# A change to a kernel

A Trainium2 kernel in Tile for eight cores. Each change is traced through the code before it is run; then its result is given, and at the end why.

## The inputs

From the reference program:

~~~python
D_MODEL = 1024
BATCH = 1
SEQ = 512
DEPTH = 1
ATTN_HEAD_DIM = 64
ATTN_WIDTH = D_MODEL // 2
ATTN_HEADS = ATTN_WIDTH // ATTN_HEAD_DIM
GLA_HEADS = 4
GLA_VAL_WIDTH = D_MODEL // 2
GLA_KEY_WIDTH = GLA_VAL_WIDTH // 2
GLA_DK = GLA_KEY_WIDTH // GLA_HEADS
GLA_DV = GLA_VAL_WIDTH // GLA_HEADS
GLA_GATE_RANK = 16
GLA_TAU = 16.0
GLA_CHUNK = 64
MIX_WIDTH = ATTN_WIDTH + GLA_VAL_WIDTH
IN_SPLITS = (ATTN_WIDTH, ATTN_WIDTH, ATTN_WIDTH,
             GLA_KEY_WIDTH, GLA_KEY_WIDTH, GLA_VAL_WIDTH, GLA_VAL_WIDTH, 2 * GLA_GATE_RANK)
IN_WIDTH = sum(IN_SPLITS)
DILATED_BRANCHES = ((128, 1), (512, 4), (2048, 16))
HALF_SPAN = 64
T5_BUCKETS = 32
T5_MAX_DISTANCE = 1024
NEG_INF = -1e30
N_EXPERTS = 32
TOP_K = 4
D_FF = D_MODEL
SWIGLU_LIMIT = 7.0
SWIGLU_ALPHA = 1.702
MOE_BLOCK = 128
NORM_EPS = 1e-5
kernel_name = "hybrid_dilated_attn_gla_moe_encoder"
_drawn_inputs = setup_float32
def setup_float32(seed: int = 0) -> dict:
    key = jax.random.key(0)
    ks = jax.random.split(key, 20)
    f32 = jnp.float32
    nrm = lambda k, shape, s: jax.random.normal(k, shape, f32) * s
    return {
        "x": nrm(ks[0], (BATCH, SEQ, D_MODEL), 1.0),
        "norm1_g": 1.0 + nrm(ks[1], (DEPTH, D_MODEL), 0.02),
        "w_in": nrm(ks[2], (DEPTH, D_MODEL, IN_WIDTH), D_MODEL ** -0.5),
        "rel_bias": nrm(ks[3], (T5_BUCKETS, ATTN_HEADS), 0.5),
        "gla_wg_fwd": nrm(ks[4], (DEPTH, GLA_GATE_RANK, GLA_KEY_WIDTH), GLA_GATE_RANK ** -0.5),
        "gla_bg_fwd": nrm(ks[5], (DEPTH, GLA_KEY_WIDTH), 0.1),
        "gla_wg_bwd": nrm(ks[6], (DEPTH, GLA_GATE_RANK, GLA_KEY_WIDTH), GLA_GATE_RANK ** -0.5),
        "gla_bg_bwd": nrm(ks[7], (DEPTH, GLA_KEY_WIDTH), 0.1),
        "gla_norm_g": 1.0 + nrm(ks[8], (DEPTH, GLA_VAL_WIDTH), 0.02),
        "w_out": nrm(ks[9], (DEPTH, MIX_WIDTH, D_MODEL), MIX_WIDTH ** -0.5),
        "norm2_g": 1.0 + nrm(ks[10], (DEPTH, D_MODEL), 0.02),
        "router_w": nrm(ks[11], (DEPTH, D_MODEL, N_EXPERTS), D_MODEL ** -0.5),
        "router_b": nrm(ks[12], (DEPTH, N_EXPERTS), 0.01),
        "moe_w1": nrm(ks[13], (DEPTH, N_EXPERTS, D_MODEL, 2 * D_FF), D_MODEL ** -0.5),
        "moe_b1": nrm(ks[14], (DEPTH, N_EXPERTS, 2 * D_FF), 0.01),
        "moe_w2": nrm(ks[15], (DEPTH, N_EXPERTS, D_FF, D_MODEL), D_FF ** -0.5),
        "moe_b2": nrm(ks[16], (DEPTH, N_EXPERTS, D_MODEL), 0.01),
        "final_g": 1.0 + nrm(ks[17], (D_MODEL,), 0.02),
    }
def setup_float32(seed=0):
    import zlib
    import numpy as np
    out = dict(_drawn_inputs(seed))
    spreads = {}
    factors = {'moe_b1': 8.0, 'moe_b2': 8.0, 'final_g': 2.874}
    for name, (base, spread) in spreads.items():
        noise = np.random.default_rng([zlib.crc32(name.encode()), seed]).standard_normal(out[name].shape)
        drawn = base * np.exp(spread * noise) if base else spread * noise
        out[name] = __import__('jax').numpy.asarray(drawn.astype(out[name].dtype))
    for name, factor in factors.items():
        out[name] = (out[name] * factor).astype(out[name].dtype)
    return out
def setup_inputs():
    return {k: jnp.asarray(v).astype(jnp.bfloat16) for k, v in setup_float32(0).items()}
~~~

## The kernel

This version passes the check below. Lines that stand in the diff are not repeated here, as marked.

~~~python
import numpy as np
import ml_dtypes
import concourse.bass as bass
from concourse import mybir
BF = mybir.dt.bfloat16
F = mybir.dt.float32
U16 = mybir.dt.uint16
U32 = mybir.dt.uint32
R = mybir.dt.float32r
ACT = mybir.ActivationFunctionType
ALU = mybir.AluOpType
AX = mybir.AxisListType
# ... lines 13 to 18 stand in the diff
    return {
        "rel_bias": (None, S8),
        "w_out": (None, None, S8),
        "router_w": (None, S8, None),
        "moe_w1": (None, S8, None, None),
        "moe_b1": (None, S8, None),
        "moe_w2": (None, S8, None, None),
        "moe_b2": (None, S8, None),
        "final_g": (S8,),
        "gla_norm_g": (None, S8),
        "gla_wg_fwd": (None, None, ("core_a", "core_b")),
        "gla_bg_fwd": (None, ("core_a", "core_b")),
        "gla_wg_bwd": (None, None, ("core_a", "core_b")),
        "gla_bg_bwd": (None, ("core_a", "core_b")),
    }
def _t5_bucket(rel):
    nb, max_exact = 16, 8
    n = np.abs(rel)
    large = max_exact + (np.log(np.maximum(n, 1).astype(np.float32) / max_exact)
                         / np.log(1024 / max_exact) * (nb - max_exact)).astype(np.int32)
    large = np.minimum(large, nb - 1)
    return (np.where(rel > 0, nb, 0) + np.where(n < max_exact, n, large)).astype(np.int32)
def _consts():
    bf = ml_dtypes.bfloat16
    i = np.arange(128)
    ident = np.eye(128)
    anti = np.eye(128)[::-1]
    tri = (i[:, None] < i[None, :]).astype(np.float64)
    ones = np.ones((128, 128))
    mf = (i[None, :] >= i[:, None]).astype(np.float64)
    mb = (i[None, :] <= i[:, None]).astype(np.float64)
    blob = np.concatenate([ident, anti, tri, ones, ident * 0.125, mf, mb], 1).astype(bf)
    delta = np.arange(1024) - 511
    cnt = ((np.abs(delta) <= 64).astype(int) + ((delta % 4 == 0) & (np.abs(delta) <= 256))
           + (delta % 16 == 0))
    cnt[1023] = 0
    oh = np.zeros((34, 1024), np.float64)
    oh[_t5_bucket(delta), np.arange(1024)] = 1.0
    oh[:, 1023] = 0
    ln = np.log(np.maximum(cnt, 1))
    hi = ln.astype(bf).astype(np.float64)
    lo = ln - hi
    hi[cnt == 0] = -1e30
    lo[cnt == 0] = 0
    oh[32], oh[33] = hi, lo
    eg = np.arange(32, dtype=np.float32).reshape(8, 4)
    return blob, oh.astype(bf), eg
def bc(ap, axis, n):
    a = ap.unsqueeze(axis)
    s = list(a.shape)
    s[axis] = n
    return a.to_broadcast(s)
def kernel(tc, ins, outs):
    nc = tc.nc
    out = outs[0]
    blob_np, oh_np, eg_np = _consts()
    c_blob = nc.inline_tensor(blob_np, "cblob")
    c_oh = nc.inline_tensor(oh_np, "coh")
# ... lines 77 to 83 stand in the diff
    psp = tc.alloc_tile_pool(name="ps", bufs=8, space=bass.MemoryType.PSUM)
    drp = tc.alloc_tile_pool(name="dr", bufs=1, space=bass.MemoryType.DRAM)
    def psf():
        return psp.tile([128, 512], F, name="ps", tag="ps")
    def psb():
        return psp.tile([128, 1024], BF, name="ps", tag="ps")
    w1d, w2d = ins["moe_w1"][0], ins["moe_w2"][0]
    wq = []
    def load_unit(e, u):
        t = wtp.tile([128, 8, 1024], BF, name="wt", tag="wt")
        src = w2d[e] if u == 2 else w1d[e][:, u * 1024:(u + 1) * 1024]
        src = src.rearrange("(k p) c -> p k c", p=128)
        for k in range(0, 8, 2):
            d = nc.sync.dma_start(out=t[:, k:k + 2, :], in_=src[:, k:k + 2, :])
            if len(wq) >= 3:
                tc.add_manual_dep(d.ins, wq[-3].ins.name, mybir.DependencyInfo(
                    mybir.DependencyClass.Sync, mybir.DependencyReason.DATA), reason="pace")
# ... lines 101 to 125 stand in the diff
            (448, 2112 + spid * 64 - (spid % 2) * 128), (512, 2048 + spid * 64)]
# ... lines 127 to 132 stand in the diff
    P.dma_start(out=wg[16:32, 64:128], in_=ins["gla_wg_bwd"][0])
    bgb = pre.tile([128, 1], BF, name="bgb")
    P.dma_start(out=bgb[0:64, :], in_=ins["gla_bg_fwd"][0].unsqueeze(1))
# ... lines 136 to 164 stand in the diff
    PT = WC[:, 1536:3584].rearrange("p (j c) -> p j c", j=4)
# ... lines 166 to 192 stand in the diff
    rwb = pre.tile([128, 32], BF, name="rwb")
    g2ob = pre.tile([128, 1], BF, name="g2ob")
    rbb = pre.tile([128, 32], BF, name="rbb")
    egt = pre.tile([128, 4], F, name="egt")
    b1r = pre.tile([32, 256], BF, name="b1r")
    b2 = cp.tile([1, 4, 1024], BF, name="b2")
    fg = cp.tile([128, 128], BF, name="fg")
    units = [[None] * 3 for _ in range(4)]
    units[0][0] = load_unit(0, 0)
    Q = nc.sync
    Q.dma_start(out=wo[0:64], in_=wod[0:512].rearrange("(r p) c -> p r c", p=64))
    Q.dma_start(out=wo[64:128], in_=wod[512:1024].rearrange("(r p) c -> p r c", p=64))
    Q.dma_start(out=xc[:], in_=xd[:, :, bass.ds(spid * 128, 128)])
    Q.dma_start(out=rwb[:], in_=ins["router_w"][0])
    Q.dma_start(out=g2ob[:], in_=ins["norm2_g"][0, bass.ds(spid * 128, 128)].unsqueeze(1))
    Q.dma_start(out=rbb[:], in_=ins["router_b"][0].partition_broadcast(128))
    Q.dma_start(out=egt[:], in_=c_eg[bass.ds(spid, 1), :].rearrange("o c -> (o c)").partition_broadcast(128))
    Q.dma_start(out=b1r[:], in_=ins["moe_b1"][0].rearrange("e (f c) -> (e f) c", c=256))
    Q.dma_start(out=b2[:], in_=ins["moe_b2"][0].unsqueeze(0))
# ... lines 212 to 324 stand in the diff
                 start=True, stop=True)
    St = pre.tile([128, 4, 128], R, name="St")
    P.memset(St[0:64, 0, :].bitcast(F), 0.0)
# ... lines 328 to 408 stand in the diff
        r1, r2 = cc.sems
        n2 = cc.remote_dma_broadcast_einops(lgg[:], pay[:], remote_sem=r2, repeat="R p c -> S p R c")
        n1 = cc.remote_dma_broadcast_einops(x2g[:], x2b[:], remote_sem=r1, repeat="R p c -> S p R c")
# ... lines 412 to 469 stand in the diff
        xgT = mp.tile([128, 8, CAP], BF, name="xgT")
        for hf in range(2):
            p = psf()
            for r4 in range(4):
                r = hf * 4 + r4
                for a in range(4):
                    T.matmul(p[:, r4 * CAP:(r4 + 1) * CAP], x2g[:, r, a * 128:(a + 1) * 128],
# ... lines 477 to 482 stand in the diff
        S.copy(CT[:, e, :], cpz[0:CAP, 0:512])
        act = mp.tile([128, 8, CAP], BF, name="act")
        for hf in range(2):
            w1 = units[e][hf]
            pg_, pl_ = psf(), psf()
            for f in range(4):
                for p, o in ((pg_, 0), (pl_, 1)):
                    for k in range(8):
                        T.matmul(p[:, f * CAP:(f + 1) * CAP], w1[:, k, f * 256 + o:f * 256 + 256:2],
                                 xgT[:, k, :], start=(k == 0), stop=(k == 7))
            bi = e * 8 + hf * 4
            v3 = lambda p: p[:, 0:4 * CAP].rearrange("p (f c) -> p f c", f=4)
            g1 = mp.tile([128, 4, CAP], BF, name="g1")
            V.tensor_tensor(g1[:], v3(pg_), bc(b1t[:, 0, bi:bi + 4], 2, CAP), ALU.add)
            V.tensor_scalar(g1[:], g1[:], 7.0, None, ALU.min)
            sg = mp.tile([128, 4, CAP], BF, name="sg")
            S.activation(sg[:], g1[:], ACT.Sigmoid, scale=1.702)
            ul = mp.tile([128, 4, CAP], BF, name="ul")
            V.tensor_tensor(ul[:], v3(pl_), bc(b1t[:, 1, bi:bi + 4], 2, CAP), ALU.add)
            V.tensor_scalar(ul[:], ul[:], -6.0, 8.0, ALU.max, ALU.min)
            V.tensor_tensor(ul[:], ul[:], g1[:], ALU.mult)
            V.tensor_tensor(act[:, hf * 4:hf * 4 + 4, :], ul[:], sg[:], ALU.mult)
        nxt = {0: [(2, 1), (2, 2), (3, 0)], 1: [(3, 1), (3, 2)]}.get(e, [])
        w2 = units[e][2]
        for c in range(2):
            p = psf()
            T.matmul(p[0:CAP, :], ones[0:1, 0:CAP], b2[:, e, c * 512:(c + 1) * 512], start=True, stop=False)
            for f in range(8):
                T.matmul(p[0:CAP, :], act[:, f, :], w2[:, f, c * 512:(c + 1) * 512], start=False, stop=(f == 7))
            S.copy(ys[:, e, c * 512:(c + 1) * 512], p[0:CAP, :])
        for (ee, u) in nxt:
            units[ee][u] = load_unit(ee, u)
    big = wtp.tile([128, 8, 1024], BF, name="wt", tag="wt")
    pt = big[:, 0:4, :].rearrange("p s (a c) -> p (s a c)", a=4).rearrange("p (s a c) -> p s a c", s=8, a=4)
    rc = big[:, 4:8, :].rearrange("p s c -> p (s c)").rearrange("p (s c) -> p s c", s=8)
# ... lines 518 to 527 stand in the diff
        n = cc.remote_dma_broadcast_einops(rc, big[:, 0:4, :].rearrange("p s c -> p (s c)").rearrange("p (s c) -> p s c", s=8),
                                           remote_sem=recv, rearrange="R p S c -> S p R c")
        cc.wait_inc(recv, n, acquire=[rc])
# ... lines 531 to 536 stand in the diff
        sq3 = mp.tile([128, 128], BF, name="sq3")
        S.activation(sq3[:], zp[:, a * 128:(a + 1) * 128], ACT.Square, accum_out=ssz[:, a:a + 1])
    V.tensor_copy(zt[:, 512:516], ssz[:])
    V.tensor_tensor(zt[:, 516:520], ssz[:], zt[:, 512:516], ALU.subtract)
    V.tensor_tensor(zt[:, 0:512].rearrange("p (a c) -> p a c", a=4), zp[:].rearrange("p (a c) -> p a c", a=4),
                    bc(fg[:], 1, 4), ALU.mult)
    big2 = wtp.tile([128, 8, 1024], BF, name="wt", tag="wt")
    zgt = mp.tile([128, 8, 520], BF, name="zgt", bufs=1)
    with tc.collective(replica_groups=G8, shared_outs=[zgt[:]], sems=1) as cc:
        (recv,) = cc.sems
        n = cc.remote_dma_broadcast_einops(zgt[:], zt[:], remote_sem=recv, repeat="R p c -> S p R c")
        cc.wait_inc(recv, n, acquire=[zgt[:]])
    st = mp.tile([128, 4], F, name="st", bufs=1)
    V.tensor_reduce(st[:], zgt[:, :, 512:520].rearrange("p r (h a) -> p a r h", h=2), AX.XY, ALU.add)
    V.tensor_scalar(st[:], st[:], 1.0 / 1024, EPS, ALU.mult, ALU.add)
    P.tensor_tensor(st[:], st[:], mhalf[:], ALU.pow)
    od = out[0].rearrange("(a p) d -> p a d", p=128)
    for a in range(4):
        V.tensor_scalar(big2[:, a, :].rearrange("p (r c) -> p r c", r=8), zgt[:, :, a * 128:(a + 1) * 128],
                        st[:, a:a + 1], None, ALU.mult)
        nc.sync.dma_start(out=od[:, a, :], in_=big2[:, a, :])
    mp.release()
    drp.release()
    psp.release()
    b8.release()
    cp.release()
    wtp.release()
~~~

## The check

Each version is built for the chip and then run in the instruction-level simulator with its race detector on. The run must end, and the outputs must be finite and agree with the reference within bounds. A version can fail by a data race, a semaphore race, a deadlock, NaN or inf, wrong values, a read of memory that it has not written, or a refusal by the build. The simulator fills memory that was never written with NaN and refuses most reads of bytes that still belong to an earlier tile. Tile gives a tile its slot at its first write; tiles of one tag take their slots in the order in which the code first writes them, while other ready work may be reordered; a deadlock over slots is found when the kernel is built. The race detector takes semaphore waits and drains, with what follows from them, as order. Queue order serves between TensorE's matmuls and transposes, except in the row-tile case below; on another engine it does not order a compute instruction's write after an earlier compute instruction's read, whatever the distance. It also counts as data races, when nothing orders them, two engines on one PSUM bank and 32-partition quadrant, reads included; two matmuls from different row tiles of one tiling mode into one bank and quadrant; and two Pool instructions in which different Q7 cores both read or both write the same 16 partitions, the cores being counted from each operand's start partition. A wait on an engine's compute instruction covers its earlier compute instructions. Most reads of SBUF or PSUM bytes last written under another tensor's name are refused, padding included.

## Change 1, to the kernel above

~~~diff
--- before.py
+++ after.py
@@ -13,6 +13,8 @@
 S8 = ("core_a", "core_b", "hbm")
 G8 = [list(range(8))]
 CAP = 96
+NW0 = 20
+NW1 = 10
 EPS = 1e-5
 DBG = None
 def input_shard_spec():
@@ -77,7 +79,6 @@
     c_eg = nc.inline_tensor(eg_np, "ceg")
     spid = nc.sync.partition_id()
     V, S, P, T = nc.vector, nc.scalar, nc.gpsimd, nc.tensor
-    S.preload_act_table_set("natural_log_exp_and_others")
     wtp = tc.alloc_tile_pool(name="wt", bufs=7)
     cp = tc.alloc_tile_pool(name="cp", bufs=1)
     b8 = tc.alloc_tile_pool(name="b8", bufs=2)
@@ -101,25 +102,27 @@
             wq.append(d)
         return t
     pre = tc.alloc_tile_pool(name="pre", bufs=1)
-    blob = cp.tile([128, 896], BF, name="blob")
-    S.dma_start(out=blob[:], in_=c_blob[:, :])
-    ident, anti, tri, ones, ident8 = (blob[:, i * 128:(i + 1) * 128] for i in range(5))
-    masks = blob[:, 640:896].bitcast(U16)
+    S.preload_act_table_set("natural_log_exp_and_others")
     rows = pre.tile([16, 128], BF, name="rows")
     S.dma_start(out=rows[0:8, :], in_=ins["norm1_g"][0].rearrange("(r p) -> r p", p=128))
     S.dma_start(out=rows[8:16, :], in_=ins["norm2_g"][0].rearrange("(r p) -> r p", p=128))
+    blob = cp.tile([128, 896], BF, name="blob")
+    ident, anti, tri, ones = (blob[:, i * 128:(i + 1) * 128] for i in range(4))
+    masks = blob[:, 640:896].bitcast(U16)
     rel = pre.tile([34, 1], BF, name="rel")
     V.memset(rel[:], 1.0)
     S.dma_start(out=rel[0:32, :], in_=ins["rel_bias"][:, :])
-    oh = pre.tile([34, 1024], BF, name="oh")
+    g2k = dict(bufs=4, tag="g2k")
+    oh = pre.tile([34, 1024], BF, name="oh", **g2k)
     S.dma_start(out=oh[:], in_=c_oh[:, :])
     x = b8.tile([128, 4, 1024], BF, name="b8", tag="b8")
     xd = ins["x"][0].rearrange("(a p) d -> p a d", p=128)
     for a in range(4):
         nc.sync.dma_start(out=x[:, a, :], in_=xd[:, a, :])
+        if a == 0:
+            nc.sync.dma_start(out=blob[:], in_=c_blob[:, :])
     wd = ins["w_in"][0].rearrange("(k p) c -> p k c", p=128)
     WS = wtp.tile([128, 8, 1024], BF, name="wt", tag="wt")
-    V.memset(WS[:, :, 32:64], 0.0)
     h64 = (spid // 2) * 64
     srcs = [(64, 2560 + spid * 64), (128, spid * 64), (192, 512 + spid * 64), (256, 1536 + h64),
             (320, 1792 + h64), (384, 1024 + spid * 64),
@@ -127,6 +130,15 @@
     nc.sync.dma_start(out=WS[:, :, 0:32], in_=wd[:, :, 3072:3104])
     for o, c in srcs:
         nc.sync.dma_start(out=WS[:, :, o:o + 64], in_=wd[:, :, bass.ds(c, 64)])
+    wrm = pre.tile([128, 512], BF, name="wrm")
+    V.memset(wrm[:], 0.0)
+    def warm(n):
+        if n:
+            p = psf()
+            for i in range(n):
+                T.matmul(p[:], wrm[:, 0:128], wrm[:], start=True, stop=True)
+    warm(NW0)
+    V.memset(WS[:, :, 32:64], 0.0)
     wg = pre.tile([32, 128], BF, name="wg")
     V.memset(wg[:], 0.0)
     P.dma_start(out=wg[0:16, 0:64], in_=ins["gla_wg_fwd"][0])
@@ -136,29 +148,14 @@
     P.dma_start(out=bgb[64:128, :], in_=ins["gla_bg_bwd"][0].unsqueeze(1))
     ngb = pre.tile([128, 1], BF, name="ngb")
     P.dma_start(out=ngb[64:128, :], in_=ins["gla_norm_g"][0].unsqueeze(1))
+    mhalf = cp.tile([128, 4], F, name="mhalf")
+    V.memset(mhalf[:], -0.5)
     cs = cp.tile([128, 1], F, name="cs")
     V.memset(cs[:], EPS)
-    mhalf = cp.tile([128, 4], F, name="mhalf")
-    V.memset(mhalf[:], -0.5)
     gps = psb()
     T.transpose(gps[:, 0:16], rows[:], ident[0:16, 0:16])
     g12 = cp.tile([128, 16], F, name="g12")
     V.tensor_copy(g12[:], gps[:, 0:16])
-    cr = pre.tile([128, 384], R, name="cr")
-    V.tensor_copy(cr[:, 0:128], ident)
-    V.tensor_copy(cr[:, 128:256], anti)
-    V.tensor_copy(cr[:, 256:384], ones)
-    idr, antir, onesr = cr[:, 0:128], cr[:, 128:256], cr[:, 256:384]
-    bv = pre.tile([1, 1024], F, name="bv", tag="AA", bufs=1)
-    for hh in range(2):
-        bp = psf()
-        T.matmul(bp[0:1, :], rel[:], oh[:, hh * 512:(hh + 1) * 512], start=True, stop=True)
-        V.tensor_copy(bv[:, hh * 512:(hh + 1) * 512], bp[0:1, :])
-    bvd = drp.tile([1, 1024], F, name="bvd")
-    P.dma_start(out=bvd[:], in_=bv[:])
-    Ebf = pre.tile([128, 896], F, name="Ebf")
-    bva = bvd[:]
-    P.dma_start(out=Ebf[:], in_=bass.AP(bva.tensor, bva.offset, [[1, 128], [1, 896]]))
     WA = wtp.tile([128, 8, 512], R, name="wt", tag="wt")
     WC = wtp.tile([128, 4096], R, name="wt", tag="wt")
     Wv = WC[:, 0:1536].rearrange("p (k c) -> p k c", k=8)
@@ -166,27 +163,9 @@
     nT = wtp.tile([128, 8, 512], R, name="wt", tag="wt")
     ss1 = pre.tile([128, 4], F, name="ss1")
     rs1 = pre.tile([128, 4], F, name="rs1")
-    for a in range(4):
-        sq = pre.tile([128, 1024], BF, name="sq", bufs=1)
-        S.activation(sq[:], x[:, a, :], ACT.Square, accum_out=ss1[:, a:a + 1])
-        tp = psb()
-        for k in range(8):
-            T.transpose(tp[:, k * 128:(k + 1) * 128], x[:, a, k * 128:(k + 1) * 128], ident)
-        V.tensor_tensor(nT[:, :, a * 128:(a + 1) * 128], tp[:].rearrange("p (k c) -> p k c", k=8),
-                        bc(g12[:, 0:8], 2, 128), ALU.mult)
-    S.activation(rs1[:], ss1[:], ACT.Ln, bias=cs[:, 0:1], scale=1.0 / 1024)
-    S.activation(rs1[:], rs1[:], ACT.Exp, scale=-0.5)
-    S.copy(WA[:, :, 0:128], WS[:, :, 0:128])
-    V.tensor_copy(WA[:, :, 128:256], WS[:, :, 128:256])
-    P.tensor_copy(WA[:, :, 256:320], WS[:, :, 256:320])
-    P.tensor_copy(WA[:, :, 320:384], WS[:, :, 256:320])
-    P.tensor_copy(WA[:, :, 384:448], WS[:, :, 320:384])
-    P.tensor_copy(WA[:, :, 448:512], WS[:, :, 320:384])
-    dg = pre.tile([128, 4, 128], R, name="dg")
-    V.tensor_tensor(dg[:], bc(ident, 1, 4), bc(rs1[:], 2, 128), ALU.mult)
-    S.copy(Wv[:], WS[:, :, 384:576])
-    Eb = pre.tile([128, 896], R, name="Eb")
-    P.tensor_copy(Eb[:], Ebf[:])
+    bv = pre.tile([1, 1024], F, name="bv", tag="AA", bufs=1)
+    bvd = drp.tile([1, 1024], F, name="bvd")
+    Ebf = pre.tile([128, 896], F, name="Ebf")
     wo = pre.tile([128, 8, 128], BF, name="wo")
     wod = ins["w_out"][0]
     xc = pre.tile([128, 4, 128], BF, name="xc")
@@ -212,113 +191,164 @@
     Q.dma_start(out=fg[:], in_=ins["final_g"][:].partition_broadcast(128))
     for e, u in ((0, 1), (0, 2), (1, 0), (1, 1), (1, 2), (2, 0)):
         units[e][u] = load_unit(e, u)
+    ENG = {mybir.EngineType.PE, mybir.EngineType.Activation, mybir.EngineType.DVE, mybir.EngineType.Pool}
+    order = tc.manual_schedule(engines=ENG)
+    order.__enter__()
+    cr = pre.tile([128, 256], R, name="cr")
+    P.tensor_copy(cr[:, 0:128], ident)
+    P.tensor_copy(cr[:, 128:256], anti)
+    idr, antir = cr[:, 0:128], cr[:, 128:256]
+    Eb = pre.tile([128, 896], R, name="Eb")
+    bva = bvd[:]
+    def norm_evac(a, tps):
+        for hf in range(2):
+            V.tensor_tensor(nT[:, hf * 4:hf * 4 + 4, a * 128:(a + 1) * 128],
+                            tps[hf][:].rearrange("p (k c) -> p k c", k=4),
+                            bc(g12[:, hf * 4:hf * 4 + 4], 2, 128), ALU.mult)
+    prev = None
+    for a in range(4):
+        sq = pre.tile([128, 1024], BF, name="sq", **g2k)
+        S.activation(sq[:], x[:, a, :], ACT.Square, accum_out=ss1[:, a:a + 1])
+        S.activation(rs1[:, a:a + 1], ss1[:, a:a + 1], ACT.Ln, bias=cs[:, 0:1], scale=1.0 / 1024)
+        S.activation(rs1[:, a:a + 1], rs1[:, a:a + 1], ACT.Exp, scale=-0.5)
+        dg = pre.tile([128, 2, 128], BF, name="dg", bufs=2)
+        V.tensor_scalar(dg[:, 0], ident, rs1[:, a:a + 1], None, ALU.mult)
+        V.scalar_tensor_tensor(dg[:, 1], ident, rs1[:, a:a + 1], dg[:, 0], ALU.mult, ALU.subtract)
+        if prev is not None:
+            norm_evac(a - 1, prev)
+        prev = []
+        for hf in range(2):
+            tp = psf()
+            for k in range(4):
+                xs = x[:, a, (hf * 4 + k) * 128:(hf * 4 + k + 1) * 128]
+                T.matmul(tp[:, k * 128:(k + 1) * 128], xs, dg[:, 0], start=True, stop=False)
+                T.matmul(tp[:, k * 128:(k + 1) * 128], xs, dg[:, 1], start=False, stop=True)
+            prev.append(tp)
+        if a == 1:
+            for hh in range(2):
+                bp = psf()
+                T.matmul(bp[0:1, :], rel[:], oh[:, hh * 512:(hh + 1) * 512], start=True, stop=True)
+                (V.tensor_copy if hh else S.copy)(bv[:, hh * 512:(hh + 1) * 512], bp[0:1, :])
+            P.dma_start(out=bvd[:], in_=bv[:])
+    S.copy(WA[:, :, 0:128], WS[:, :, 0:128])
+    norm_evac(3, prev)
+    P.tensor_copy(WA[:, :, 256:320], WS[:, :, 256:320])
+    P.tensor_copy(WA[:, :, 320:384], WS[:, :, 256:320])
+    P.dma_start(out=Ebf[:], in_=bass.AP(bva.tensor, bva.offset, [[1, 128], [1, 896]]))
+    V.tensor_copy(WA[:, :, 128:256], WS[:, :, 128:256])
+    P.tensor_copy(WA[:, :, 384:448], WS[:, :, 320:384])
+    P.tensor_copy(WA[:, :, 448:512], WS[:, :, 320:384])
+    P.tensor_copy(Eb[:], Ebf[:])
     def projT(o, M):
         p = psf()
         for k in range(8):
             T.matmul(p[0:M, :], WA[:, k, o:o + M], nT[:, k, :], start=(k == 0), stop=(k == 7))
         return p
     zg = projT(0, 128)
-    Rp = psf()
-    T.matmul(Rp[:], onesr, dg[:].rearrange("p a c -> p (a c)"), start=True, stop=True)
-    Rb = pre.tile([128, 512], F, name="Rb")
-    S.copy(Rb[:], Rp[:])
-    zT = pre.tile([32, 512], BF, name="zT")
-    V.tensor_tensor(zT[:], zg[0:32, :], Rb[0:32], ALU.mult)
-    gt = pre.tile([128, 512], F, name="gt")
-    V.tensor_tensor(gt[64:128], zg[64:128, :], Rb[64:128], ALU.mult)
-    qkp = projT(128, 128)
-    lp = psf()
-    T.matmul(lp[:], wg[:], zT[:], start=True, stop=True)
-    gqp = projT(256, 128)
-    gkp = projT(384, 128)
-    qT = pre.tile([64, 512], R, name="qT")
-    kT = pre.tile([64, 512], R, name="kT")
-    V.scalar_tensor_tensor(qT[:], qkp[0:64, :], 0.125, Rb[0:64], ALU.mult, ALU.mult)
-    V.tensor_tensor(kT[:], qkp[64:128, :], Rb[64:128], ALU.mult)
-    g2k = dict(bufs=4, tag="g2k")
     bgf = pre.tile([128, 2], F, name="bgf")
     V.tensor_copy(bgf[:, 0:1], bgb[:])
     V.tensor_scalar(bgf[:, 1:2], bgb[:], -1.0, None, ALU.mult)
     ngf = pre.tile([128, 1], F, name="ngf")
     V.tensor_copy(ngf[64:128], ngb[64:128])
+    zT = pre.tile([32, 512], BF, name="zT")
+    V.tensor_copy(zT[:], zg[0:32, :])
+    qkp = projT(128, 128)
+    lp = psf()
+    T.matmul(lp[:], wg[:], zT[:], start=True, stop=True)
+    g2k = dict(bufs=4, tag="g2k")
     ab = pre.tile([128, 512], F, name="ab", **g2k)
     S.activation(ab[:], lp[:], ACT.Abs, bias=bgf[:, 0:1])
+    rl = pre.tile([128, 512], F, name="rl", **g2k)
+    S.activation(rl[:], lp[:], ACT.Relu, bias=bgf[:, 1:2], scale=-1.0)
     S.activation(ab[:], ab[:], ACT.Exp, scale=-1.0)
     S.activation(ab[:], ab[:], ACT.Ln, bias=1.0)
-    rl = pre.tile([128, 512], F, name="rl", **g2k)
-    S.activation(rl[:], lp[:], ACT.Relu, bias=bgf[:, 1:2], scale=-1.0)
+    gt = pre.tile([128, 512], F, name="gt")
+    S.copy(gt[64:128], zg[64:128, :])
+    S.copy(Wv[:], WS[:, :, 384:576])
+    gc = pre.tile([128, 512], F, name="gc")
+    P.tensor_scalar(gc[64:128], gt[64:128], -80.0, None, ALU.max)
+    qT = pre.tile([64, 512], R, name="qT")
+    kT = pre.tile([64, 512], R, name="kT")
+    V.tensor_scalar(qT[:], qkp[0:64, :], 0.125, None, ALU.mult)
+    V.tensor_copy(kT[:], qkp[64:128, :])
+    gqp = projT(256, 128)
+    nm = pre.tile([128, 4], F, name="nm")
+    den = pre.tile([128, 4], F, name="den")
+    lgt = []
+    for a in range(4):
+        p = psf()
+        T.matmul(p[:], qT[:, a * 128:(a + 1) * 128], kT[:], start=True, stop=False)
+        T.matmul(p[:], antir, Eb[:, 384 - 128 * a:896 - 128 * a], start=False, stop=True)
+        lgt.append(p)
+    pes = [pre.tile([128, 512], R, name="pe", bufs=4) for a in range(4)]
+    def softmax(a):
+        V.reduce_max(nm[:, a:a + 1], lgt[a][:], AX.X, negate=True)
+        S.activation(pes[a][:], lgt[a][:], ACT.Exp, bias=nm[:, a:a + 1], accum_out=den[:, a:a + 1])
+    softmax(0)
     Bc = pre.tile([128, 513], F, name="Bc")
     V.memset(Bc[:, 0:1], 0.0)
     V.tensor_tensor_scan(Bc[:, 1:513], rl[:], ab[:], 0.0, ALU.add, ALU.add)
     Br = pre.tile([128, 4], F, name="Br")
-    V.tensor_copy(Br[0:64, :], Bc[0:64, 64:513:128])
-    V.tensor_copy(Br[64:128, :], Bc[64:128, 64:513:128])
+    V.tensor_copy(Br[:], Bc[:, 64:513:128])
     Dd = pre.tile([128, 4, 128], F, name="Dd", **g2k)
     c4 = lambda ap: ap.rearrange("p (n c) -> p n c", n=4)
     V.tensor_tensor(Dd[0:64], bc(Br[0:64], 2, 128), c4(Bc[0:64, 1:513]), ALU.subtract)
     P.tensor_tensor(Dd[64:128], c4(Bc[64:128, 0:512]), bc(Br[64:128], 2, 128), ALU.subtract)
     wdec = pre.tile([128, 3], F, name="wdec")
     V.tensor_tensor(wdec[:], Br[:, 0:3], Br[:, 1:4], ALU.subtract)
-    S.activation(wdec[:], wdec[:], ACT.Exp, scale=1.0 / 16)
+    softmax(1)
     E1 = pre.tile([128, 512], F, name="E1", **g2k)
     E2 = pre.tile([128, 512], F, name="E2", **g2k)
     Ddf = Dd[:].rearrange("p n c -> p (n c)")
+    S.activation(E2[:], Ddf, ACT.Exp, scale=-1.0 / 16)
     S.activation(E1[:], Ddf, ACT.Exp, scale=1.0 / 16)
-    S.activation(E2[:], Ddf, ACT.Exp, scale=-1.0 / 16)
-    P.tensor_tensor(E2[:], E2[:], Rb[:], ALU.mult)
-    P.tensor_tensor(E1[:], E1[:], Rb[:], ALU.mult)
+    S.activation(wdec[:], wdec[:], ACT.Exp, scale=1.0 / 16)
+    softmax(2)
+    gkp = projT(384, 128)
     qd = pre.tile([128, 512], R, name="qd")
     kd = pre.tile([128, 512], R, name="kd")
     V.tensor_tensor(kd[:], gkp[:], E2[:], ALU.mult)
     V.scalar_tensor_tensor(qd[:], gqp[:], 0.125, E1[:], ALU.mult, ALU.mult)
-    nm = pre.tile([128, 4], F, name="nm")
-    den = pre.tile([128, 4], F, name="den")
-    pes = []
-    for a in range(4):
-        p = psf()
-        T.matmul(p[:], qT[:, a * 128:(a + 1) * 128], kT[:], start=True, stop=False)
-        T.matmul(p[:], antir, Eb[:, 384 - 128 * a:896 - 128 * a], start=False, stop=True)
-        V.reduce_max(nm[:, a:a + 1], p[:], AX.X, negate=True)
-        pe = pre.tile([128, 512], R, name="pe", bufs=2)
-        S.activation(pe[:], p[:], ACT.Exp, bias=nm[:, a:a + 1], accum_out=den[:, a:a + 1])
-        V.reciprocal(den[:, a:a + 1], den[:, a:a + 1])
-        di = pre.tile([128, 128], R, name="di", bufs=2)
-        P.tensor_scalar(di[:], ident, den[:, a:a + 1], None, ALU.mult)
-        pes.append((pe, di))
-        tp = psf()
-        for j in range(4):
-            T.matmul(tp[:, j * 128:(j + 1) * 128], pe[:, j * 128:(j + 1) * 128], di[:], start=True, stop=True)
-        (V.tensor_copy if a % 2 else S.copy)(
-            PT[:, :, a * 128:(a + 1) * 128], tp[:].rearrange("p (j c) -> p j c", j=4))
+    softmax(3)
+    S.activation(gc[64:128], gc[64:128], ACT.Exp, scale=-1.0)
+    S.activation(gc[64:128], gc[64:128], ACT.Ln, bias=1.0)
+    S.activation(gc[64:128], gc[64:128], ACT.Exp, scale=-1.0)
     vv = pre.tile([128, 4, 192], R, name="vv")
     for a in range(4):
         p = psf()
         for k in range(8):
             T.matmul(p[:, 0:192], nT[:, k, a * 128:(a + 1) * 128], Wv[:, k, :],
                      start=(k == 0), stop=(k == 7))
-        S.activation(vv[:, a, :], p[:, 0:192], ACT.Copy, scale=rs1[:, a:a + 1])
-    gc = pre.tile([128, 512], F, name="gc")
-    P.tensor_scalar(gc[64:128], gt[64:128], -80.0, None, ALU.max)
-    S.activation(gc[64:128], gc[64:128], ACT.Exp, scale=-1.0)
-    S.activation(gc[64:128], gc[64:128], ACT.Ln, bias=1.0)
-    S.activation(gc[64:128], gc[64:128], ACT.Exp, scale=-1.0)
-    P.tensor_scalar(gt[64:128], gt[64:128], ngf[64:128, 0:1], None, ALU.mult)
-    P.tensor_tensor(gt[64:128], gt[64:128], gc[64:128], ALU.mult)
+        S.copy(vv[:, a, :], p[:, 0:192])
     AA = pre.tile([128, 2, 4, 128], R, name="AA", tag="AA", bufs=1)
     P.memset(AA[:].bitcast(F), 0.0)
-    for di_ in range(2):
-        lo = di_ * 64
-        p = psf()
-        for n in range(4):
-            sl = slice(n * 128, (n + 1) * 128)
-            T.matmul(p[:, sl], kd[lo:lo + 64, sl], qd[lo:lo + 64, sl], start=True, stop=True)
-        V.copy_predicated(AA[:, di_], bc(masks[:, di_ * 128:di_ * 128 + 128], 1, 4),
-                          p[:].rearrange("p (n c) -> p n c", n=4))
     kp = psf()
     for n in range(4):
         T.matmul(kp[:, n * 128:(n + 1) * 128], kd[:, n * 128:(n + 1) * 128], idr, start=True, stop=True)
     kdt = pre.tile([128, 512], R, name="kdt")
     S.copy(kdt[:], kp[:])
+    for d in range(2):
+        lo = d * 64
+        p = psf()
+        for n in range(4):
+            sl = slice(n * 128, (n + 1) * 128)
+            T.matmul(p[:, sl], kd[lo:lo + 64, sl], qd[lo:lo + 64, sl], start=True, stop=True)
+        V.copy_predicated(AA[:, d], bc(masks[:, d * 128:d * 128 + 128], 1, 4),
+                          p[:].rearrange("p (n c) -> p n c", n=4))
+    tps = []
+    for a in range(4):
+        di = pre.tile([128, 128], R, name="di", bufs=4)
+        V.reciprocal(den[:, a:a + 1], den[:, a:a + 1])
+        V.tensor_scalar(di[:], ident, den[:, a:a + 1], None, ALU.mult)
+        tps.append(di)
+    def probs(a):
+        tp = psf()
+        for j in range(4):
+            T.matmul(tp[:, j * 128:(j + 1) * 128], pes[a][:, j * 128:(j + 1) * 128], tps[a][:],
+                     start=True, stop=True)
+        (V.tensor_copy if a % 2 else S.copy)(
+            PT[:, :, a * 128:(a + 1) * 128], tp[:].rearrange("p (j c) -> p j c", j=4))
+    probs(0)
     Mp = psf()
     for n in range(4):
         T.matmul(Mp[:, n * 128:(n + 1) * 128], kdt[:, n * 128:(n + 1) * 128], vv[:, n, 64:192],
@@ -328,81 +358,92 @@
     P.memset(St[64:128, 3, :].bitcast(F), 0.0)
     U = pre.tile([128, 4, 128], F, name="U", **g2k)
     M3 = Mp[:].rearrange("p (n c) -> p n c", n=4)
+    V.tensor_copy(U[0:64, 0, :], M3[0:64, 0, :])
+    V.tensor_copy(U[64:128, 3, :], M3[64:128, 3, :])
     for i in range(3):
-        for lo, order in ((0, (0, 1, 2, 3)), (64, (3, 2, 1, 0))):
+        for lo, order_ in ((0, (0, 1, 2, 3)), (64, (3, 2, 1, 0))):
             hs = slice(lo, lo + 64)
-            n, n1 = order[i], order[i + 1]
+            n, n1 = order_[i], order_[i + 1]
             w = wdec[hs, min(n, n1):min(n, n1) + 1]
-            src = M3[hs, n, :] if i == 0 else U[hs, n, :]
-            S.activation(St[hs, n1, :], src, ACT.Copy, scale=w)
+            S.activation(St[hs, n1, :], U[hs, n, :], ACT.Copy, scale=w)
             if i < 2:
-                if i == 0:
-                    V.tensor_copy(U[hs, n, :], M3[hs, n, :])
                 V.scalar_tensor_tensor(U[hs, n1, :], U[hs, n, :], w, M3[hs, n1, :], ALU.mult, ALU.add)
+    for a in range(1, 4):
+        probs(a)
     op = psf()
     for n in range(4):
         sl = slice(n * 128, (n + 1) * 128)
         T.matmul(op[:, sl], vv[:, n, 64:192], AA[:, 0, n, :], start=True, stop=False)
         T.matmul(op[:, sl], vv[:, n, 64:192], AA[:, 1, n, :], start=False, stop=False)
         T.matmul(op[:, sl], St[:, n, :], qd[:, sl], start=False, stop=True)
+    ap_ = psf()
+    for j in range(4):
+        T.matmul(ap_[0:64, :], vv[:, j, 0:64], PT[:, j, :], start=(j == 0), stop=(j == 3))
+    P.tensor_scalar(gt[64:128], gt[64:128], ngf[64:128, 0:1], None, ALU.mult)
+    P.tensor_tensor(gt[64:128], gt[64:128], gc[64:128], ALU.mult)
     mixT = pre.tile([128, 512], BF, name="mixT")
     osq = pre.tile([128, 512], BF, name="osq")
     S.activation(osq[:], op[:], ACT.Square)
     sp = psf()
     T.matmul(sp[:], ones, osq[:], start=True, stop=True)
+    S.copy(mixT[0:64, :], ap_[0:64, :])
+    V.tensor_tensor(gt[64:128], gt[64:128], op[64:128, :], ALU.mult)
     rst = pre.tile([128, 512], F, name="rst", **g2k)
     S.activation(rst[64:128], sp[64:128, :], ACT.Ln, bias=cs[64:128, 0:1], scale=1.0 / 128)
     S.activation(rst[64:128], rst[64:128], ACT.Exp, scale=-0.5)
-    V.tensor_tensor(gt[64:128], gt[64:128], rst[64:128], ALU.mult)
-    V.tensor_tensor(mixT[64:128, :], op[64:128, :], gt[64:128], ALU.mult)
-    ap_ = psf()
-    for j in range(4):
-        T.matmul(ap_[0:64, :], vv[:, j, 0:64], PT[:, j, :], start=(j == 0), stop=(j == 3))
-    S.copy(mixT[0:64, :], ap_[0:64, :])
+    V.tensor_tensor(mixT[64:128, :], gt[64:128], rst[64:128], ALU.mult)
+    order.__exit__(None, None, None)
     identf = pre.tile([128, 128], F, name="identf")
     P.tensor_copy(identf[:], ident)
-    iot = cp.tile([128, CAP], BF, name="iot")
-    P.iota(iot[:], pattern=[[1, CAP]], base=0, channel_multiplier=0,
+    iot = cp.tile([128, CAP], F, name="iot")
+    P.iota(iot[:], pattern=[[1, CAP]], base=4096, channel_multiplier=0,
            allow_small_or_imprecise_dtypes=True)
+    onef = pre.tile([128, 1], F, name="onef")
+    P.memset(onef[:], 1.0)
     g2o = pre.tile([128, 1], F, name="g2o")
     P.tensor_copy(g2o[:], g2ob[:])
     rbf = pre.tile([128, 32], F, name="rbf")
     P.tensor_copy(rbf[:], rbb[:])
     rwf = pre.tile([128, 32], F, name="rwf")
     P.tensor_scalar(rwf[:], rwb[:], g2o[:, 0:1], None, ALU.mult)
+    xps = psb()
+    for a in range(4):
+        T.transpose(xps[:, a * 128:(a + 1) * 128], xc[:, a, :], ident)
+    xcT = pre.tile([128, 512], BF, name="xcT")
+    V.tensor_copy(xcT[:], xps[:, 0:512])
     bps = psb()
     T.transpose(bps[:, 0:32], b1r[:, 0:256:2], ident[0:32, 0:32])
     T.transpose(bps[:, 32:64], b1r[:, 1:256:2], ident[0:32, 0:32])
     b1t = cp.tile([128, 2, 32], F, name="b1t")
     V.tensor_copy(b1t[:, 0, :], bps[:, 0:32])
     V.tensor_scalar(b1t[:, 1, :], bps[:, 32:64], 1.0, None, ALU.add)
+    warm(NW1)
     mixg = b8.tile([128, 8, 512], BF, name="b8", tag="b8")
     with tc.collective(replica_groups=G8, shared_outs=[mixg[:]], sems=1) as cc:
         (recv,) = cc.sems
         n = cc.remote_dma_broadcast_einops(mixg[:], mixT[:], remote_sem=recv, repeat="R p c -> S p R c")
         cc.wait_inc(recv, n, acquire=[mixg[:]])
     xp = psf()
-    for a in range(4):
-        for r in range(8):
-            T.matmul(xp[:, a * 128:(a + 1) * 128], mixg[:, r, a * 128:(a + 1) * 128], wo[:, r, :],
-                     start=(r == 0), stop=(r == 7))
-    x2f = pre.tile([128, 512], F, name="x2f", **g2k)
-    V.tensor_tensor(x2f[:], xp[:], xc[:].rearrange("p a c -> p (a c)"), ALU.add)
+    for r in range(8):
+        T.matmul(xp[:], wo[:, r, :], mixg[:, r, :], start=(r == 0), stop=(r == 7))
+    x2T = pre.tile([128, 512], F, name="x2T", **g2k)
+    V.tensor_tensor(x2T[:], xp[:], xcT[:], ALU.add)
+    xsq = pre.tile([128, 512], F, name="xsq", **g2k)
+    S.activation(xsq[:], x2T[:], ACT.Square)
+    lgp = psf()
+    for a in range(4):
+        T.matmul(lgp[:, a * 32:(a + 1) * 32], x2T[:, a * 128:(a + 1) * 128], rwf[:], start=True, stop=True)
+    for a in range(4):
+        T.matmul(lgp[:, 128 + a:129 + a], xsq[:, a * 128:(a + 1) * 128], onef[:], start=True, stop=True)
+    pay = pre.tile([128, 132], F, name="pay")
+    V.tensor_copy(pay[:], lgp[:, 0:132])
+    tpf = psf()
+    for a in range(4):
+        T.transpose(tpf[:, a * 128:(a + 1) * 128], x2T[:, a * 128:(a + 1) * 128], identf[:])
     x2b = pre.tile([128, 512], BF, name="x2b")
-    S.copy(x2b[:], x2f[:])
-    pay = pre.tile([128, 132], F, name="pay")
-    for a in range(4):
-        sq2 = pre.tile([128, 128], BF, name="sq2", bufs=2)
-        S.activation(sq2[:], x2f[:, a * 128:(a + 1) * 128], ACT.Square, accum_out=pay[:, 128 + a:129 + a])
-    tpf = psf()
-    for a in range(4):
-        T.transpose(tpf[:, a * 128:(a + 1) * 128], x2f[:, a * 128:(a + 1) * 128], identf[:])
-    x2T = pre.tile([128, 512], F, name="x2T", **g2k)
-    V.tensor_copy(x2T[:], tpf[:])
-    lgp = psf()
-    for a in range(4):
-        T.matmul(lgp[:, a * 32:(a + 1) * 32], x2T[:, a * 128:(a + 1) * 128], rwf[:], start=True, stop=True)
-    V.tensor_copy(pay[:, 0:128], lgp[:, 0:128])
+    S.copy(x2b[:], tpf[:])
+    x2f = cp.tile([128, 512], F, name="x2f")
+    V.tensor_copy(x2f[:], tpf[:])
     x2g = b8.tile([128, 8, 512], BF, name="b8", tag="b8")
     lgg = pre.tile([128, 8, 132], F, name="lgg", tag="AA", bufs=1)
     with tc.collective(replica_groups=G8, shared_outs=[x2g[:], lgg[:]], sems=2) as cc:
@@ -412,58 +453,60 @@
         cc.wait_inc(r2, n2, acquire=[lgg[:]])
         cc.wait_inc(r1, n1, acquire=[x2g[:]])
     lgs = pre.tile([128, 132], F, name="lgs")
-    V.tensor_reduce(lgs[:], lgg[:].rearrange("p r c -> p c r"), AX.X, ALU.add)
     rs2 = cp.tile([128, 4], F, name="rs2")
-    V.tensor_scalar(rs2[:], lgs[:, 128:132], 1.0 / 1024, EPS, ALU.mult, ALU.add)
-    P.tensor_tensor(rs2[:], rs2[:], mhalf[:], ALU.pow)
+    V.tensor_reduce(lgs[:, 128:132], lgg[:, :, 128:132].rearrange("p r c -> p c r"), AX.X, ALU.add)
+    S.activation(rs2[:], lgs[:, 128:132], ACT.Ln, bias=cs[:, 0:1], scale=1.0 / 1024)
+    S.activation(rs2[:], rs2[:], ACT.Exp, scale=-0.5)
+    V.tensor_reduce(lgs[:, 0:128], lgg[:, :, 0:128].rearrange("p r c -> p c r"), AX.X, ALU.add)
     lg = pre.tile([128, 4, 32], F, name="lg")
+    V.tensor_tensor(lg[:], lgs[:, 0:128].rearrange("p (a c) -> p a c", a=4), bc(rs2[:], 2, 32), ALU.mult)
+    V.tensor_tensor(lg[:], lg[:], bc(rbf[:], 1, 4), ALU.add)
     mx8 = pre.tile([128, 4, 8], F, name="mx8")
     ix8 = pre.tile([128, 4, 8], U32, name="ix8")
     for a in range(4):
-        V.scalar_tensor_tensor(lg[:, a, :], lgs[:, a * 32:(a + 1) * 32], rs2[:, a:a + 1], rbf[:],
-                               ALU.mult, ALU.add)
         V.max(mx8[:, a, :], lg[:, a, :])
+    for a in range(4):
         V.max_index(ix8[:, a, :], mx8[:, a, :], lg[:, a, :])
     ixf = pre.tile([128, 4, 4], F, name="ixf")
     V.tensor_copy(ixf[:], ix8[:, :, 0:4])
-    gv = pre.tile([128, 4, 4], F, name="gv")
-    V.tensor_tensor(gv[:], mx8[:, :, 0:4], mx8[:, :, 0:1].to_broadcast([128, 4, 4]), ALU.subtract)
-    S.activation(gv[:], gv[:], ACT.Exp)
-    gs = pre.tile([128, 4], F, name="gs")
-    V.tensor_reduce(gs[:], gv[:], AX.X, ALU.add)
-    V.reciprocal(gs[:], gs[:])
-    V.tensor_tensor(gv[:], gv[:], bc(gs[:], 2, 4), ALU.mult)
-    eq = pre.tile([128, 16, 4], F, name="eq")
-    for e in range(4):
-        V.tensor_scalar(eq[:, e::4, :], ixf[:], egt[:, e:e + 1], None, ALU.is_equal)
-    mk = pre.tile([128, 16], F, name="mk")
-    V.tensor_reduce(mk[:], eq[:], AX.X, ALU.add)
+    eq = pre.tile([128, 4, 4, 4], F, name="eq")
+    V.tensor_tensor(eq[:], bc(ixf[:], 2, 4), bc(bc(egt[:], 1, 4), 3, 4), ALU.is_equal)
     mkb = pre.tile([128, 16], BF, name="mkb")
-    V.tensor_copy(mkb[:], mk[:])
-    for e in range(4):
-        V.tensor_tensor(eq[:, e::4, :], eq[:, e::4, :], gv[:], ALU.mult)
-    gl = cp.tile([128, 16], F, name="gl")
-    V.tensor_reduce(gl[:], eq[:], AX.X, ALU.add)
+    with nc.allow_low_precision(reason="0/1 counts are exact"):
+        V.tensor_reduce(mkb[:], eq[:].rearrange("p a e k -> p (a e) k"), AX.X, ALU.add)
     pp = psf()
     T.matmul(pp[:, 0:16], tri, mkb[:], start=True, stop=False)
     T.matmul(pp[:, 4:16], ones, mkb[:, 0:12], start=False, stop=False)
     T.matmul(pp[:, 8:16], ones, mkb[:, 0:8], start=False, stop=False)
     T.matmul(pp[:, 12:16], ones, mkb[:, 0:4], start=False, stop=True)
     pos = cp.tile([128, 16], F, name="pos")
-    V.tensor_scalar(mk[:], mk[:], 4096.0, -4096.0, ALU.mult, ALU.add)
-    V.tensor_tensor(pos[:], mk[:], pp[:, 0:16], ALU.add)
+    V.scalar_tensor_tensor(pos[:], mkb[:], 4096.0, pp[:, 0:16], ALU.mult, ALU.add)
+    gv = pre.tile([128, 4, 4], F, name="gv")
+    P.tensor_tensor(gv[:], mx8[:, :, 0:4], mx8[:, :, 0:1].to_broadcast([128, 4, 4]), ALU.subtract)
+    S.activation(gv[:], gv[:], ACT.Exp)
+    gs = pre.tile([128, 4], F, name="gs")
+    gl = cp.tile([128, 16], F, name="gl")
+    def gates():
+        V.tensor_reduce(gs[:], gv[:], AX.X, ALU.add)
+        V.reciprocal(gs[:], gs[:])
+        V.tensor_tensor(gv[:], gv[:], bc(gs[:], 2, 4), ALU.mult)
+        V.tensor_tensor(eq[:], eq[:], bc(gv[:], 2, 4), ALU.mult)
+        V.tensor_reduce(gl[:], eq[:].rearrange("p a e k -> p (a e) k"), AX.X, ALU.add)
+    gates()
+    dum = pre.tile([128, 16], F, name="dum")
+    S.activation(dum[:], gl[:], ACT.Sigmoid)
     pre.release()
     mp = tc.alloc_tile_pool(name="mp", bufs=2)
     P1 = mp.tile([128, 16, CAP], BF, name="P1", bufs=1)
     Pg = mp.tile([128, 16, CAP], BF, name="Pg", bufs=1)
-    for e in range(4):
+    def onehots(e):
         for a in range(4):
             i = a * 4 + e
             V.tensor_scalar(P1[:, i, :], iot[:], pos[:, i:i + 1], rs2[:, a:a + 1], ALU.is_equal, ALU.mult)
-    for e in range(4):
         for a in range(4):
             i = a * 4 + e
             P.tensor_scalar(Pg[:, i, :], iot[:], pos[:, i:i + 1], gl[:, i:i + 1], ALU.is_equal, ALU.mult)
+    onehots(0)
     CT = mp.tile([CAP, 4, 512], BF, name="CT", bufs=1)
     ys = mp.tile([CAP, 4, 1024], BF, name="ys", bufs=1)
     for e in range(4):
@@ -477,6 +520,8 @@
                              P1[:, a * 4 + e, :], start=(a == 0), stop=(a == 3))
             V.tensor_tensor(xgT[:, hf * 4:hf * 4 + 4, :], p[:, 0:4 * CAP].rearrange("p (r c) -> p r c", r=4),
                             bc(g12[:, 8 + hf * 4:12 + hf * 4], 2, CAP), ALU.mult)
+        if e < 3:
+            onehots(e + 1)
         cpz = psb()
         for a in range(4):
             T.transpose(cpz[0:CAP, a * 128:(a + 1) * 128], Pg[:, a * 4 + e, :], ident)
@@ -518,10 +563,9 @@
     for a in range(4):
         for c in range(2):
             p = psf()
-            T.matmul(p[:], ident8, x2g[:, c * 4:c * 4 + 4, a * 128:(a + 1) * 128], start=True, stop=False)
             for e in range(4):
                 T.matmul(p[:], CT[:, e, a * 128:(a + 1) * 128], ys[:, e, c * 512:(c + 1) * 512],
-                         start=False, stop=(e == 3))
+                         start=(e == 0), stop=(e == 3))
             (S.copy if c else V.tensor_copy)(pt[:, c * 4:c * 4 + 4, a, :], p[:].rearrange("p (s c) -> p s c", s=4))
     with tc.collective(replica_groups=G8, shared_outs=[rc], sems=1) as cc:
         (recv,) = cc.sems
@@ -531,6 +575,9 @@
     zp = psf()
     for r in range(8):
         T.matmul(zp[:], ident, rc[:, r, :], start=(r == 0), stop=(r == 7))
+    x3 = mp.tile([128, 512], F, name="x3", bufs=1)
+    V.tensor_tensor(x3[:], zp[:], x2f[:], ALU.add)
+    zp = x3
     zt = mp.tile([128, 520], BF, name="zt", bufs=1)
     ssz = mp.tile([128, 4], F, name="ssz", bufs=1)
     for a in range(4):
~~~

### Trace

1. Hunks in order.
- Constants NW0 and NW1 are added, and the activation table preload moves.
- `blob` loads on the sync queue after x block 0. `ident8` goes. `oh` joins tag `g2k` (4 slots).
- `wrm` and `warm` add matmuls that are never read. The `WS[:, :, 32:64]` memset moves after the loads.
- The `cr`, `bv` and `Ebf` work, the norm loop, and the copies into `WA` and `Wv` leave their place ahead of the weight loads. They reappear after the loop `for e, u in ((0, 1), ...)`, inside `tc.manual_schedule(engines=ENG)`.
- The norm is folded into `nT` through a two-term diagonal `dg`, and `Rb` goes.
- Attention and GLA are reordered, with 4 slots for `pe` and 4 for `di`.
- The x2 stage is computed transposed. `pay`, the router, `iot` (base 4096), `pos`, the gates and `onehots` are rewritten.
- The residual moves from the ident8 matmul to `x3`, so `x2f` lives in `cp`.

2. Early DMAs. `blob` is written by a sync DMA, and `ident` is read later through the same tile, so Tile tracks the dependency. `rel` is memset to 1 and then its rows 0:32 are loaded, while rows 32 and 33 stay 1. `wrm` is memset before `warm(20)`. Each warm matmul has start=True and stop=True into one bank, all on the same queue with full tiles. These places close.

3. The memset of `WS[:, :, 32:64]` now follows the loads. The loads write 0:32 and 64 upward (offsets 64 to 512, each 64 wide), so columns 32:64 are written only by the memset, and before `S.copy(WA[:, :, 0:128], ...)` in code. Nothing is overwritten. WS's first write is now the sync DMA to `WS[:, :, 0:32]`; that matters for slots.

4. Tag `wt` has `wtp = tc.alloc_tile_pool(name="wt", bufs=7)`. Does moving the compute past the loads change the order of first writes? Before the change, the code's first writes were WS, then nT (the first V.tensor_tensor of the norm loop), WA (`S.copy(WA[:, :, 0:128]`), WC (`S.copy(Wv[:]`), and only then `units[0][0] = load_unit(0, 0)`, (0,1), (0,2): seven tiles. Units (1,0) and on had to wait for releases of WS, WA, nT and WC, all of which come from work that already held its slots.

5. After the change, by hand:
- slot 1: WS, by DMA.
- slot 2: unit (0,0), written by `units[0][0] = load_unit(0, 0)`.
- slot 3: (0,1).
- slot 4: (0,2).
- slot 5: (1,0).
- slot 6: (1,1).
- slot 7: (1,2).
- eighth: (2,0), with no free slot.
- ninth: nT, written in `norm_evac(0, ...)`, called at a = 1.
- tenth: WA, at `S.copy(WA[:, :, 0:128], WS[:, :, 0:128])`.
- eleventh: WC, at `S.copy(Wv[:], ...)`.

The calls `WA = wtp.tile(...)`, `WC` and `nT` still stand ahead of the loads, but a slot is taken at the first write, not at that call. `PT = WC[...]` is only a view and writes nothing.

6. Can one of the seven slots come free before (2,0)? WS is last read by the copies into WA and by `S.copy(Wv[:], WS[:, :, 384:576])`. Those copies write WA and WC, which are tenth and eleventh and queue behind (2,0). Unit (0,0) is read by `w1 = units[e][hf]` for e = 0, after mixg, the router and the gather, all of which need nT through projT. The other units are read later still. So no release is reachable: (2,0) waits for WS or a unit, WS waits for WA and WC, and those wait behind (2,0).

7. Would letting nT pass ahead of (2,0) help? The seven slots are already held by WS and six units, whose loads depend on nothing computed. The pace dependency in `load_unit` links a DMA only to the third DMA before it, so it does not hold loads back for the compute. nT, WA and WC would still find no slot. The manual order covers PE, Activation, DVE and Pool, not sync, so it does not put the loads later either.

8. Tag `g2k`: oh, sq0, sq1, sq2 fill the four slots. sq3 needs a release, which sq0 gives once its Square finishes. ab, rl, Dd, E2 and E1 then follow, with ab and rl freed by the scan, which stands before Dd's write. No cycle is found here.

9. PSUM under the fixed order: zg, qkp, lp, gqp and lgt 0 to 3 make eight banks. gkp is the ninth. zg is freed by the V copy to `zT` and the S copy to `gt`, and both stand ahead of anything waiting for gkp. In the norm loop at most two pairs plus two bias banks are live. This closes too.

10. Arithmetic. `iot` runs 4096 to 4191 in float32, and `pos` is 4096·mask + rank, so a token not selected has a small rank and cannot match. `scalar_tensor_tensor` there has a single PSUM input, which the Trainium skill's PSUM page requires of a VectorE instruction. `xp` is out columns by tokens, as is `xcT`. `lgp` columns 128 to 131 get column sums through `onef`; with start=True their zero-region clearing removes bits, not the data of finished groups, as the skill's PSUM page states. `x3 = zp + x2f` replaces the eight one-eighth residuals with the core's own slice once. No wrong value is seen.

11. `x2f` moves to `cp`, and `pre` is released before `mp`, so the late read of `x2f` holds its own bytes. `dum` only warms the Sigmoid table. `gates` reads `gv` after the Pool subtract and the S Exp, both tracked.

12. Weighing. The slot cycle on `wt` is met when the kernel is built, before any simulated instruction, and it follows on every schedule that loads the units as written: eight DMA-written tiles plus three compute-written tiles against seven slots, with the only early release behind the blocked writes. No other fault was found. The forecast is a deadlock over slots: WS and six expert units fill the pool, while unit (2,0), nT, WA and WC wait.

Verdict before the run: it deadlocks (chance of passing: 10 in 100).

### Result

The version deadlocked.

~~~text
concourse.bass_interp.DeadlockException: Deadlock detected!
Tile wt_237 (needed by I-238, InstDMACopy from kernel.py::98) is waiting for a slot of tag 'wt' (without tag= or offset=, a tile's tag is its name) of pool 'wt' (bufs=7); all of that tag's slots are held by wt_129, wt_197, wt_212, wt_217, wt_222, wt_227, wt_232.
If the tiles on a line above must be live at the same time, raise bufs= for their tag or give some of them another tag.
Core 0, ins I-241, InstDMACopy from kernel.py::98 deadlocked waiting for instruction I-238, InstDMACopy from kernel.py::98 to complete in instruction I-241
Core 0, ins I-280, InstTensorTensor from kernel.py::205 deadlocked waiting for instruction I-238, InstDMACopy from kernel.py::98 to start in instruction I-280
Core 0, ins I-281, InstTensorTensor from kernel.py::205 deadlocked waiting for instruction I-238, InstDMACopy from kernel.py::98 to start in instruction I-281
Core 0, ins I-281, InstTensorTensor from kernel.py::205 deadlocked waiting for instruction I-280, InstTensorTensor from kernel.py::205 to start in instruction I-281
Core 0, ins I-305, InstTensorCopy from kernel.py::231 deadlocked waiting for instruction I-281, InstTensorTensor from kernel.py::205 to start in instruction I-305
Core 0, ins I-306, InstDMACopy from kernel.py::232 deadlocked waiting for instruction I-305, InstTensorCopy from kernel.py::231 to complete in instruction I-306
Core 0, ins I-312, InstTensorScalarPtr from kernel.py::215 deadlocked waiting for instruction I-305, InstTensorCopy from kernel.py::231 to start in instruction I-312
Core 0, ins I-313, InstTensorScalarPtr from kernel.py::216 deadlocked waiting for instruction I-312, InstTensorScalarPtr from kernel.py::215 to complete in instruction I-313
Core 0, ins I-314, InstTensorTensor from kernel.py::205 deadlocked waiting for instructi
~~~

## Trying a fix

Steps 5 and 6 found this: `wt_237`, written by I-238, is unit (2,0), and the seven listed holders are WS and six units. I-280 at line 205 is nT's write. The message is cut. A repair must first-write nT, WA and WC before unit (1,0).

~~~diff
--- before.py
+++ after.py
@@ -190,5 +190,5 @@
     Q.dma_start(out=b2[:], in_=ins["moe_b2"][0].unsqueeze(0))
     Q.dma_start(out=fg[:], in_=ins["final_g"][:].partition_broadcast(128))
-    for e, u in ((0, 1), (0, 2), (1, 0), (1, 1), (1, 2), (2, 0)):
+    for e, u in ((0, 1), (0, 2)):
         units[e][u] = load_unit(e, u)
     ENG = {mybir.EngineType.PE, mybir.EngineType.Activation, mybir.EngineType.DVE, mybir.EngineType.Pool}
@@ -394,4 +394,6 @@
     V.tensor_tensor(mixT[64:128, :], gt[64:128], rst[64:128], ALU.mult)
     order.__exit__(None, None, None)
+    for e, u in ((1, 0), (1, 1), (1, 2), (2, 0)):
+        units[e][u] = load_unit(e, u)
     identf = pre.tile([128, 128], F, name="identf")
     P.tensor_copy(identf[:], ident)
~~~

WS, three units, nT, WA and WC now make exactly seven first writes. The four later loads take the slots of WS, nT, WA and WC, whose last reads all stand in the ordered region before them. The later units, `big` and `big2` follow as before. What remains is risk the deadlock may have hidden: another slot cycle, or a race in the rewritten stages. Chance of passing: 82 in 100.

The patched version was refused by the build.

~~~text
(CopyPredicated: I-514)Source Kernel "test_kernel:timed_kernel"File "kernel.py",line 336 [INTERNAL_ERROR] [NCC_IXCG864] ISA check failed - Please open a support ticket at https:/issues/new. You may also be able to obtain more information using the 'XLA_IR_DEBUG' and 'XLA_HLO_DEBUG' environment variables.
~~~

### A second try, on top of the first

The run shows that the slot cycle is gone and that another fault, which it hid, now shows. The build names CopyPredicated I-514 at line 336, the `d = 0` call that writes `AA[:, 0]`, and says only that an ISA check failed. Its operands are those of the passing kernel; the order around it, its banks and its addresses changed. The fixed order puts `P.memset(AA[:].bitcast(F), 0.0)` just ahead, so the call likely has to wait for both Pool and TensorE. That this breaks its encoding is likely at most. A repair can supply the same masked AA through another instruction. The masks are exact 0 and 1 in bfloat16, so a multiply from PSUM gives it and writes all of AA, which makes the memset needless. The `d = 1` call is mended with it.

~~~diff
--- before.py
+++ after.py
@@ -109,5 +109,5 @@
     blob = cp.tile([128, 896], BF, name="blob")
     ident, anti, tri, ones = (blob[:, i * 128:(i + 1) * 128] for i in range(4))
-    masks = blob[:, 640:896].bitcast(U16)
+    masks = blob[:, 640:896]
     rel = pre.tile([34, 1], BF, name="rel")
     V.memset(rel[:], 1.0)
@@ -322,5 +322,4 @@
         S.copy(vv[:, a, :], p[:, 0:192])
     AA = pre.tile([128, 2, 4, 128], R, name="AA", tag="AA", bufs=1)
-    P.memset(AA[:].bitcast(F), 0.0)
     kp = psf()
     for n in range(4):
@@ -334,6 +333,6 @@
             sl = slice(n * 128, (n + 1) * 128)
             T.matmul(p[:, sl], kd[lo:lo + 64, sl], qd[lo:lo + 64, sl], start=True, stop=True)
-        V.copy_predicated(AA[:, d], bc(masks[:, d * 128:d * 128 + 128], 1, 4),
-                          p[:].rearrange("p (n c) -> p n c", n=4))
+        V.tensor_tensor(AA[:, d], p[:].rearrange("p (n c) -> p n c", n=4),
+                        bc(masks[:, d * 128:d * 128 + 128], 1, 4), ALU.mult)
     tps = []
     for a in range(4):
~~~

No CopyPredicated remains at a printed place, and `tensor_tensor` with one PSUM input, a broadcast operand and an R output already stands in `norm_evac`. AA keeps its values as long as the masked products are finite, which the centred decay exponents make likely. Its first write moves to VectorE, after `bv` has been read. The main risk is that the check objects to something the neighbouring instructions share, or that a race or wrong values follow. Chance of passing: 66 in 100.

The patched version passed the check.

The run confirms that the slot cycle is gone and that the build accepts the masked multiply; the patched version was not run on a chip. For the check the patch cures the slot cycle and avoids the refused instruction, while why CopyPredicated was refused stays unproven, the two waits included. In the kernel before change 1 the `AA` memset on Pool and the matmuls also stand ahead of the call, so by the printed code that pair of dependencies is not new. The first try's "must" was too strict: more slots for the tag, or another tag for some of its tiles, would also break the cycle where SBUF has the room; neither was tried. It gives up issuing units (1,0) to (2,0) before the compute, and the select: a non-finite masked product would no longer be dropped. Removing the memset was not tested alone.

## Why change 1 failed

The rule comes from the stated check: a tile takes its slot at its first write, tiles of one tag are first written in code order, and a tile past `bufs` needs a release from work that does not wait behind it.

Before change 1 the load loop was the same, but `nT`, `WA` and `WC` were first written ahead of it, so every later unit waited only for work that already held its slots.

The second rule is that the build must accept each instruction. It refused the `copy_predicated` and accepted a `tensor_tensor` multiply by the same masks in its place. The runs do not show which condition of the ISA check failed.

On a chip. The build stops while the instructions are being ordered, so no program exists and nothing reaches a chip.

The trace in hindsight. The forecast was right for the version as handed in, and by the true cause. Step 5 decided it: it listed first writes instead of `tile()` calls and found (2,0) eighth of eleven. Step 6 closed the cycle, and step 7 rightly noted that letting `nT` pass would not free a slot.

A second fault was hidden behind the first and was not named: once the slots were cured, the build refused the `copy_predicated` into `AA`. The trace looked at slots, banks and arithmetic, and not at whether the build accepts each instruction.

The failing version was never simulated, so the checks in steps 8 to 11 had no run of their own. The patched version keeps the code those steps cover, and it passed. The deciding steps 5 and 6 hold and rest on no left-out line.

To carry over. When compute is moved past prefetch loads that share a pool tag, list the tiles by first write, not by `tile()` call, and check that each tile past `bufs` can get a slot from work that does not itself wait behind that tile. A deadlock found at build time can hide a later refusal, so a cured cycle does not clear the rest of the change.
